# A change to a kernel

A Trainium2 kernel in raw Bass. Each change is traced through the code before it is run; then its result is given, and at the end why.

## The inputs

From the reference program:

~~~python
D_MODEL = 1024
BATCH = 1
SEQ = 256
DEPTH = 2
N_BRANCH = 4
A_HEADS = 4
A_HEAD_DIM = 128
A_WIDTH = A_HEADS * A_HEAD_DIM
IDX_HEADS = 4
IDX_DIM = 64
TOPK_MAX = 256
CB_WIDTH = 512
CB_CONV = 31
CC_WIDTH = 512
CC_CONV = 3
SB_HEADS = 4
SB_HEAD_DIM = 128
SB_WIDTH = SB_HEADS * SB_HEAD_DIM
D_FF = 2816
FFN_CONV = 3
ROPE_THETA = 500000.0
ROT_FRACTION_DIV = 4
BLOCK_Q = 128
NORM_EPS = 1e-6
SPLIT_SIZES = (A_WIDTH, A_WIDTH, A_WIDTH, IDX_HEADS * IDX_DIM, IDX_DIM, IDX_HEADS,
               2 * CB_WIDTH, 3 * CC_WIDTH, 3 * SB_WIDTH, N_BRANCH * D_MODEL)
N_IN = sum(SPLIT_SIZES)
RMS_EPS = 1e-6
Q_BLOCK = 128
MLA_HEADS = 4
MLA_NOPE = 64
MLA_ROPE = 32
MLA_V = 64
MLA_Q_LORA = 256
MLA_KV_LORA = 128
MLA_WIDTH = MLA_HEADS * MLA_V
ROPE_THETA_2 = 10000.0
GDN_HEADS = 4
GDN_DK = 128
GDN_DV = 128
GDN_CONV = 4
GDN_CHUNK = 64
GDN_WIDTH = GDN_HEADS * GDN_DV
MOBA_HEADS = 4
MOBA_DH = 64
MOBA_BLOCK = 256
MOBA_TOPK = 3
MOBA_WIDTH = MOBA_HEADS * MOBA_DH
T5_BUCKETS = 32
def setup_inputs(seed=0):
    out = dict(first_inputs(seed))
    for name, value in second_inputs(seed + 1).items():
        if name != "x":
            out[name + "_2"] = value
    return out
def setup_inputs(seed=0):
    import zlib
    import numpy as np
    out = dict(_drawn_inputs(seed))
    spreads = {}
    factors = {'g_qa': 6.894,
     'g_ka': 6.419,
     'cb_ln_b': 5.441,
     'norm_w_2': 8.0,
     'mla_q_norm_2': 8.0,
     'mla_w_uq_2': 2.901,
     'mla_kv_norm_2': 8.0,
     'gdn_norm_w_2': 8.0,
     't5_table_2': 4.911,
     'final_norm_w_2': 2.782}
    for name, (base, spread) in spreads.items():
        noise = np.random.default_rng([zlib.crc32(name.encode()), seed]).standard_normal(out[name].shape)
        drawn = base * np.exp(spread * noise) if base else spread * noise
        out[name] = __import__('jax').numpy.asarray(drawn.astype(out[name].dtype))
    for name, factor in factors.items():
        out[name] = (out[name] * factor).astype(out[name].dtype)
    return out
~~~

## The kernel

This version passes the check below. Parts that the changes do not touch are left out, as marked.

~~~python
from contextlib import ExitStack
import numpy as np
import concourse.bass as bass
from concourse import mybir
F32 = mybir.dt.float32
F32R = mybir.dt.float32r
I32 = mybir.dt.int32
ALU = mybir.AluOpType
ACT = mybir.ActivationFunctionType
AX = mybir.AxisListType
P = 128
S = 256
# ... lines 13 to 39 left out
MIX_IN = (("glu_b", "chans", 4, 2372), ("glu_a", "chans", 4, 1860), ("idx", "toks", 324, 1536), ("aq", "toks", 512, 0),
          ("ak", "toks", 512, 512), ("av", "toks", 512, 1024), ("sq", "chans", 4, 4420), ("sk", "chans", 4, 4932),
          ("sv", "toks", 512, 5444), ("gc", "chans", 4, 3396), ("xc", "chans", 4, 3908), ("gb", "chans", 4, 2884))
# ... lines 43 to 50 stand in the diff
TWO_PARTS = 40
def mix0(l):
# ... lines 53 to 56 left out
    return mix0(L) + l * TWO_PARTS
CONV_TAPS = [[0], [1], [2], [3], [4], [5, 6], [7], [8], [9], [10], [11, 12], [13], [14], [15], [16], [17, 18], [19], [20],
# ... lines 59 to 78 stand in the diff
    out = {}
    for task, places in plan.items():
# ... lines 81 to 85 left out
class Tasks:
    def __init__(self, **programs):
        self.programs = {n: (g, next(g, None)) for n, g in programs.items()}
    def run(self, steps):
        for task, step in steps:
            g, due = self.programs.get(task, (None, None))
            while due == step:
                due = next(g, None)
            if g:
                self.programs[task] = (g, due)
class Values:
    def __init__(self, sems):
        self.sems, self.table, self.bank, self.left = sems, {}, {}, {}
        self.first = True
        self.begin()
    def begin(self):
        self.count = dict.fromkeys(self.sems, 0)
    def up(self, name):
        self.count[name] += 1
        return self.sems[name], 1
    def now(self, name):
        return self.sems[name], self.count[name]
    def put(self, name, *key):
        self.table[key] = self.now(name)
    def at(self, *key):
        return self.table.get(key, (None, 0)) if self.first else self.table[key]
# ... lines 112 to 117 left out
SEMS = ("hi.a", "lo.v", "first.p", "second.p", "init.v",
        "norm.a", "norm.v", "norm.g", "norm.p", "mix.a", "mix.v", "ffn.a", "ffn.v", "two.a", "two.v",
        "tables.v", "tables.a", "tables.p", "conv.p", "conv.a", "conv.v", "conv.g",
# ... lines 121 to 128 stand in the diff
        def sb(name, shape, dt=F32):
            return ctx.enter_context(nc.sbuf_tensor(name, shape, dt))
        def sem(name):
            return ctx.enter_context(nc.semaphore("s_" + name.replace(".", "_")))
# ... lines 133 to 140 left out
        hhi, hlo = hboth[:, 0], hboth[:, 1]
        cst = sb("cst", [P, NCN])
        par = sb("par", [P, L * NPL])
        onesb = sb("onesb", [P, 128])
# ... lines 145 to 151 stand in the diff
        ptb = sb("ptb", [P, 3, 4, 128])
        pt = [[ptb[:, 0], None], [ptb[:, 1], ptb[:, 2]]]
# ... lines 154 to 166 left out
        def part2(o, n):
            return w2[:, o:o + n]
# ... lines 169 to 174 left out
        def two(ap):
            return ap.rearrange("p (c s) -> p c s", c=2)
        def paired(ap):
            return ap.rearrange("p (c s) -> p s c", c=2)
        def ordered(ap):
            return ap.rearrange("p (u s c) -> p u c s", c=2, s=P)
# ... lines 181 to 186 left out
        def blocks(ap):
            return ap.rearrange("p (t n) -> p t n", t=2)
        def cols(h):
            return slice(h * P, h * P + P)
# ... lines 191 to 215 left out
        F = [(fhi[:, q], flo[:, q]) for q in range(2)]
# ... lines 217 to 219 left out
        yT = c4(part2(18432, 2048))
        gm = part2(20480, 1536)
        bia = c4(part2(22016, 1024))
        toepB, flipB = bufE[:, :], bufC[:, 896:1024]
# ... lines 224 to 232 stand in the diff
        lgm = [bufC[:, :], bufD[:, :]]
        cqT = bufE[:, 0:512].rearrange("p (k s) -> p k s", k=2)
# ... lines 235 to 237 left out
        cv = blocks(gm[:, 1024:1536])
        xw = blocks(part2(18432, 2048))
        mgs, cgs, zs = c4(big[:, 0:2 * S]), c4(big[:, 2 * S:4 * S]), c4(big[:, 4 * S:8 * S])
        qc, kc, vc = (c4(big[:, o * S:(o + 4) * S]) for o in (8, 12, 16))
# ... lines 242 to 253 left out
        qg, WT = vc, kc
        W3, W0 = ([fin[:, i, h] for h in range(2)] for i in range(2))
        Ut = blocks(flat(qc))
# ... lines 257 to 263 stand in the diff
            return st[:, o:o + n]
        def th(ap):
# ... lines 266 to 279 stand in the diff
        V = Values(SEM)
        up, now, put, at = V.up, V.now, V.put, V.at
# ... lines 282 to 309 left out
        def by_k(ap):
            return ap.rearrange("(k p) n -> p k n", p=P)
# ... lines 312 to 340 left out
        def part_raw(j):
            i, k0, k1, c0, c1 = parts[j]
            _, k, n = loads[i]
            return ring[:, i % NSLOT, 0:k * n].rearrange("p (k n) -> p k n", k=k)[:, k0:k1, c0:c1]
# ... lines 345 to 350 stand in the diff
            def take(self, e, kind, *key):
                b = self.turn[kind] % 4 + (4 if kind == "s" else 0)
                self.turn[kind] += 1
                for left in V.left.get(self.held[b], {}).values():
                    e.wait_ge(*left)
                self.held[b], V.bank[key] = key, b
                return banks[b]
        def bank(*key):
            return banks[V.bank.get(key, 0)]
        def leave(name, *key):
            V.left.setdefault(key, {})[name] = now(name)
        def tensor(e):
# ... lines 363 to 367 left out
            def turn(o, i_):
                n = i_.shape[0]
                return e.transpose(o, i_, ident[0:n, 0:n])
            def awake(bk, n):
                for _ in range(n):
                    group(bk[:, 0:P], [(onesb[:, :], onesb[:, :])])
            def low_ready(j):
                e.wait_ge(*at("lo", j))
            def chans(j, held, n, src, k0, opens, closes, mid=None):
                wh, wl = part_of(whi, j), part_of(wlo, j)
                sh, sl = src
                kn = wh.shape[1]
                e.wait_ge(SEM["hi.a"], j + 1)
                for s_ in (sh, sl):
                    for u in range(n):
                        o = held[u // 2][:, (u % 2) * S:(u % 2) * S + S]
                        for k in range(kn):
                            done = e.matmul(o, wh[:, k, cols(u)], paired(s_[:, k0 + k, :]), stop=False, skip_group_check=True,
                                            start=opens and k == 0 and s_ is sh and u % 2 == 0)
                done.then_inc(*up("first.p"))
                if mid:
                    mid()
                low_ready(j)
                for u in range(n):
                    o = held[u // 2][:, (u % 2) * S:(u % 2) * S + S]
                    for k in range(kn):
                        done = e.matmul(o, wl[:, k, cols(u)], paired(sh[:, k0 + k, :]), start=False, stop=closes,
                                        skip_group_check=True)
                done.then_inc(*up("second.p"))
            def toks(j, held, n, src, k0, opens, closes, mid=None):
                wh, wl = part_of(whi, j), part_of(wlo, j)
                sh, sl = src
                kn = wh.shape[1]
                e.wait_ge(SEM["hi.a"], j + 1)
                for u in range(2):
                    for k in range(kn):
                        for s_ in (sh, sl):
                            done = e.matmul(held[u][:, 0:n], s_[:, k0 + k, cols(u)], paired(wh[:, k, 0:n]), stop=False,
                                            start=opens and k == 0 and s_ is sh, skip_group_check=True)
                done.then_inc(*up("first.p"))
                if mid:
                    mid()
                low_ready(j)
                for u in range(2):
                    for k in range(kn):
                        done = e.matmul(held[u][:, 0:n], sh[:, k0 + k, cols(u)], paired(wl[:, k, 0:n]), start=False, stop=closes,
                                        skip_group_check=True)
                done.then_inc(*up("second.p"))
# ... lines 416 to 424 left out
            def last_pairs(j, acc, pairs, tag, l, following):
                for tb in range(2):
                    for n, ((sh, sl), k0, ready) in enumerate(pairs):
                        for nh in range(2):
                            part = j + 2 * n + nh
                            wh, wl = part_of(whi, part), part_of(wlo, part)
# ... lines 431 to 454 left out
            def chans_first(j, held_of, name, l, mid, after):
                held = []
                def products(i, tb, blocks_):
                    wh = part_of(whi, j + i)
# ... lines 459 to 465 left out
                begins = name == "mix" and l == 0
# ... lines 467 to 475 left out
                for i in range(4):
# ... lines 477 to 480 left out
                    wl = part_of(wlo, j + i)
# ... lines 482 to 629 left out
            hh = (hhi, hlo)
            def mix_p(l):
                j = mix0(l)
                side = Tasks(conv=conv_p(l), indexer=indexer_p(l), sparse=sparse_p(l), stick=stick_p(l),
                             **({"tables": tables_p(l)} if l == 0 else {}))
                def between(j):
                    return lambda: side.run(MIX_AT.get(2 * (j - mix0(l)), ()))
                def behind(j):
                    side.run(MIX_AT.get(2 * (j - mix0(l)) + 1, ()))
                for name, kind, n, _ in MIX_IN:
                    if name == "glu_b":
                        chans_first(j, lambda u: ps.take(e, "m", name, l, u), "mix", l, between, behind)
# ... lines 642 to 648 stand in the diff
                        j += 1
# ... lines 650 to 662 stand in the diff
                            behind(j)
                            j += 1
                        put("second.p", name, l, hf)
# ... lines 666 to 673 left out
            def ffn_p(l):
# ... lines 675 to 684 left out
                for i6 in range(6):
                    n = 4 if i6 < 5 else 2
                    for name in ("gate", "up"):
                        if i6 == 0 and name == "gate":
                            chans_first(j, lambda u: ps.take(e, "m", name, l, i6, u), "ffn", l, lambda j: lambda: None,
                                        lambda j: None)
# ... lines 691 to 697 stand in the diff
                        put("second.p", name, l, i6)
                    if i6 == 1:
# ... lines 700 to 704 left out
            def bias_p(l):
                for h in range(4):
                    yield h
                    bk = ps.take(e, "s", "bias", h)
                    e.wait_ge(DMA["bi"], 64)
# ... lines 710 to 718 stand in the diff
                group(bk[:, 8:12], [(onesb[:, :], gv[:, 0])]).then_inc(*up("decay.p"))
                put("decay.p", "gsum", l)
                yield 3
                for tb in range(2):
                    bk = ps.take(e, "s", "gcT", l, tb)
                    if tb == 0:
                        e.wait_ge(*at("edl", "in", l))
                    for h in range(4):
                        done = turn(bk[:, cols(h)], gc[:, tb, h:h + 1].to_broadcast([P, P]))
                    done.then_inc(*up("decay.p"))
                    put("decay.p", "gcT", l, tb)
# ... lines 730 to 738 left out
            def latent_p(l):
# ... lines 740 to 815 left out
            def others_p(l):
                yield 0
                squares_p("others.p", l, qsq, "qc")
                yield 1
                for tb in range(2):
                    scores_p("others.p", l, tb, qc, "A")
                for tb in range(2):
                    yield 2 + tb
                    bk = ps.take(e, "s", "vT", l, tb)
                    e.wait_ge(*at("vc", l))
                    for h in range(4):
                        done = turn(bk[:, cols(h)], vc[:, h, cols(tb)])
                    done.then_inc(*up("others.p"))
                    put("others.p", "vT", l, tb)
                yield 4
                bk = ps.take(e, "s", "egT", l)
                e.wait_ge(*at("egc", l))
                for h in range(4):
                    done = turn(bk[:, cols(h)], egc[:, 1, h:h + 1].to_broadcast([P, P]))
                done.then_inc(*up("others.p"))
                put("others.p", "egT", l)
            def delta_p(l):
# ... lines 838 to 875 left out
                lo, up_ = half_rows
# ... lines 877 to 940 left out
                for p_ in range(2):
# ... lines 942 to 944 left out
                    for j in range(2):
                        for tb in range(2):
                            done = turn(bk[:, j * S + tb * P:j * S + tb * P + P],
                                        rs[:, 0, tb, 2 * p_ + j:2 * p_ + j + 1].to_broadcast([P, P]))
                    done.then_inc(*up("delta.p"))
# ... lines 950 to 956 stand in the diff
                def behind(j):
                    side.run(TWO_AT.get(2 * (j - two0(l)) + 1, ()))
                for name, _, _ in TWO_IN:
                    if name == "kc":
# ... lines 961 to 979 stand in the diff
                acc = {}
                for n, c in enumerate(OUT_ORDER):
                    if n == 2:
                        last_pairs(j, acc, [(hh, 2 * c_, ("fin", l, c_)) for c_ in OUT_ORDER[2:]], "two", l,
# ... lines 984 to 986 left out
                    src, k0 = {0: (W0, 0), 3: (W3, 0)}.get(c, (hh, 2 * c))
# ... lines 988 to 993 left out
            def values_and_gate(j, hv, hg, k0, opens, closes, mid):
                wh, wl = part_of(whi, j), part_of(wlo, j)
                e.wait_ge(SEM["hi.a"], j + 1)
                for half_ in range(2):
                    w_ = (wh, wl)[half_]
                    for u in range(4):
                        for k in range(2):
                            for s_ in ((hhi, hlo) if half_ == 0 else (hhi,)):
                                begins = opens and half_ == 0 and k == 0 and s_ is hhi and u != 3
                                if u < 2:
# ... lines 1004 to 1010 stand in the diff
                        mid()
                        low_ready(j)
# ... lines 1013 to 1021 left out
        def scalar(e):
            cut = [0]
            def split_hi(j):
# ... lines 1025 to 1029 left out
                if j >= NPART:
                    e.wait_ge(SEM["first.p"], j - NPART + 1)
                    e.wait_ge(*at("lo", j - NPART))
                e.activation(part_of(whi, j), part_raw(j), ACT.Copy).then_inc(*up("hi.a"))
# ... lines 1034 to 1037 left out
            def square_a(name, l, x_in, tb):
                for nh in range(2):
# ... lines 1040 to 1043 left out
                    e.activation(flat(sgb[:, 2 * nh:2 * nh + 2]), x[:, tb, 512 * nh:512 * nh + 512], ACT.Square, scale=1.0 / 32,
                                 accum_out=st[:, q:q + 1]).then_inc(*up("norm.a"))
# ... lines 1046 to 1199 left out
            def mix_a(l):
                j = mix0(l)
                side = Tasks(conv=conv_a(l), indexer=indexer_a(l), sparse=sparse_a(l), stick=stick_a(l), short=short_a(l),
# ... lines 1203 to 1258 left out
                for n_b, (key, bi, name, _) in enumerate(BRANCHES):
                    for hf in range(2):
# ... lines 1261 to 1265 left out
                        for i in range(2):
                            bk = bank(name, "gate", l, hf, i)
                            if i == 0:
                                e.wait_ge(*at(name, "gate", l, hf))
                                if n_b or hf:
                                    e.wait_ge(*at("gated", l, 2 * n_b + hf - 1))
# ... lines 1272 to 1279 left out
                        if n_b == 3 and hf == 1:
                            for q in range(2):
                                if q == 0:
                                    e.wait_ge(*at(name, "gate", l, hf))
                                e.wait_ge(*at("merged", l, 3, q))
                                e.activation(split(hhi[:, 2 * q:2 * q + 2]), ordered3(mer1[:, 2 * q:2 * q + 2]), ACT.Copy).then_inc(*up("mix.a"))
# ... lines 1286 to 1291 left out
                for q in range(2, 4):
                    e.wait_ge(*at("merged", l, 3, q))
                    e.activation(split(hhi[:, 2 * q:2 * q + 2]), ordered3(mer1[:, 2 * q:2 * q + 2]), ACT.Copy).then_inc(*up("mix.a"))
# ... lines 1295 to 1298 left out
            def bias_rows():
                e.wait_ge(DMA["sc"], 16)
                e.wait_ge(*at("yd", L - 1))
                for h in range(4):
                    e.dma_start(toepB[:, h * S:(h + 1) * S], a["toep"][h]).then_inc(DMA["bi"], 16)
                e.dma_start(flipB, a["flip"]).then_inc(DMA["fl"], 16)
# ... lines 1305 to 1310 stand in the diff
                    for i in range(4):
                        split_to(j + 4)
                        j += 1
                    for i in range(n // 2):
                        if i == 0:
                            e.wait_ge(*at("gate", l, i6))
                        if i6 == 0:
                            if i == 0:
                                e.wait_ge(*at("gpad", l))
                            for u in range(2):
                                e.activation(two(gpad[:, i, u, 2:258]), sides(bank("gate", l, 0, 2 * i + u))[0],
                                             ACT.Copy).then_inc(*up("ffn.a"))
# ... lines 1323 to 1326 left out
                        e.activation(split(gpad[:, i, :, 2:258]), ordered(bk[:, :]), ACT.Copy).then_inc(*up("ffn.a"))
# ... lines 1328 to 1335 left out
                    for i in range(n // 2):
# ... lines 1337 to 1339 left out
                        e.activation(F[i6 % 2][0][:, 2 * i:2 * i + 2], fy[:, 2 * i:2 * i + 2], ACT.Copy).then_inc(*up("ffn.a"))
# ... lines 1341 to 1344 left out
            def taps_a(l):
                for i, tag in enumerate(("kc", "qc", "vc")):
                    yield i
                    for p_ in range(2):
                        d2 = flat((kc, qc, vc)[i][:, 2 * p_:2 * p_ + 2])
                        e.wait_ge(*at("taps", l, tag, p_))
# ... lines 1351 to 1356 stand in the diff
                e.wait_ge(*at("t4a", l))
                e.activation(t4b, t4a, ACT.Abs).then_inc(*up("decay.a"))
                e.wait_ge(*now("decay.a"))
                e.activation(t4b, t4b, ACT.Exp, scale=-1.0).then_inc(*up("decay.a"))
                e.activation(ebn, bg[:, :, 0:4], ACT.Exp, scale=-1.0).then_inc(*up("decay.a"))
                e.wait_ge(*now("decay.a"))
                e.activation(t4b, t4b, ACT.Ln, bias=1.0).then_inc(*up("decay.a"))
                put("decay.a", "ea", l)
                yield 2
                e.wait_ge(*at("edl", "in", l))
                e.activation(egc, gc, ACT.Exp).then_inc(*up("decay.a"))
                put("decay.a", "egc", l)
                e.activation(edl0, edl0, ACT.Exp).then_inc(*up("decay.a"))
                put("decay.a", "edl", l)
                yield 3
                for tb in range(2):
                    e.wait_ge(*at("Dm", "in", l, tb))
                    e.activation(Dm[:, tb], Dm[:, tb], ACT.Exp).then_inc(*up("decay.a"))
                    put("decay.a", "Dm", l, tb)
            def pair_out_a(l, tag, c0):
                for tb in range(2):
                    bk = bank(tag, "out", l, tb)
                    e.wait_ge(*at(tag, "out", l, tb))
                    e.activation(yT[:, c0:c0 + 2, cols(tb)], heads(bk[:, 0:2 * P], 2), ACT.Copy).then_inc(*up("latent.a"))
                    put("latent.a", tag, "out", "in", l, tb)
                    leave("latent.a", tag, "out", l, tb)
            def latent_a(l):
                yield 0
                for tb in range(2):
                    s0 = 16 + 8 * tb
                    e.wait_ge(*at("m0", "in", l, tb))
                    e.activation(mtmp[:, tb, 0:256], m0[:, tb, 0:256], ACT.Square,
                                 accum_out=st[:, s0:s0 + 1]).then_inc(*up("latent.a"))
# ... lines 1390 to 1436 left out
            def others_a(l):
                yield 0
                squares_a("others.a", l, qc, qsq, "qc")
            def delta_a(l):
                yield 1
                squares_a("delta.a", l, kc, ksq, "kc")
                for lv in range(1, 7):
                    yield 4 + 2 * lv
                    r = half_rows[1] if lv == 6 else slice(0, P)
                    e.wait_ge(*at("M", l, lv))
                    if lv > 1:
                        e.wait_ge(*at("MT", l, lv - 1))
                    else:
                        e.wait_ge(*at("A", l, 1))
                    e.activation(Mm[r], by64(bank("M", l, lv))[r], ACT.Copy).then_inc(*up("delta.a"))
                    put("delta.a", "M", "in", l, lv)
                    leave("delta.a", "M", l, lv)
                yield 18
                e.wait_ge(*at("W", l))
                e.activation(WT[:, :, cols(1)], heads(bank("W", l)[:, :]), ACT.Copy).then_inc(*up("delta.a"))
                leave("delta.a", "W", l)
                put("delta.a", "WT", l)
                for tb in range(2):
                    yield 19 + 2 * tb
                    bk = bank("o", l, tb)
                    e.wait_ge(*at("o", l, tb))
                    e.activation(sqo[:, :, cols(tb)], heads(bk[:, :]), ACT.Square).then_inc(*up("delta.a"))
                    put("delta.a", "osq", l, tb)
                    e.activation(o4[:, :, cols(tb)], heads(bk[:, :]), ACT.Copy).then_inc(*up("delta.a"))
                    leave("delta.a", "o", l, tb)
                put("delta.a", "o4", l)
            def outs_a(l):
                for step, c in enumerate(OUT_ORDER):
# ... lines 1470 to 1478 left out
                    e.activation(dst, yT[:, 2 * c:2 * c + 2], ACT.Copy).then_inc(*up("outs.a"))
                    put("outs.a", "fin", "hi", l, c)
            def two_a(l):
                for k, name in enumerate(("mla_w_uq_2", "mla_w_ukv_2")):
                    src = a[name][l].rearrange("(k p) n -> p k n", p=P) if k == 0 else a[name][l]
# ... lines 1484 to 1490 stand in the diff
                    leave("two.a", *key)
                for n, (name, _, _) in enumerate(TWO_IN):
                    for i in range(4):
                        side.run(TWO_AT.get(2 * (j - two0(l)), ()))
# ... lines 1495 to 1497 left out
                    if name in ("kc", "qc", "vc"):
# ... lines 1499 to 1504 left out
                        if name == "kc":
                            e.wait_ge(*at("z4", l))
                            for c in range(4):
                                e.activation(two(gdp[:, c // 2, c % 2, 3:259]), sides(bank(name, l, c))[0],
                                             ACT.Copy).then_inc(*up("two.a"))
                                put("two.a", "kc_high", l, c)
                        for i in range(2):
# ... lines 1512 to 1518 left out
                            e.wait_ge(*at("taps", l, "kc" if name == "qc" else "qc", i))
                            e.activation(split(gdp[:, i, :, 3:259]), ordered(bk[:, :]), ACT.Copy).then_inc(*up("two.a"))
                            for u in range(2):
                                last_tap(2 * i + u, ordered(bk[:, :])[:, u])
                            put("two.a", "gdp", l, name, i)
                            leave("two.a", name, l, i)
                    elif name == "m0":
# ... lines 1526 to 1532 stand in the diff
                        for i, dst in enumerate((cq, ck)):
                            if i == 0:
                                e.wait_ge(*at(name, "done", l))
                            e.activation(split(dst), ordered(bank(name, l, i)[:, :]), ACT.Copy,
# ... lines 1537 to 1539 left out
                    elif name == "cvg":
                        for tb in range(2):
                            if tb == 0:
                                e.wait_ge(*at(name, "done", l))
                            e.activation(cv[:, tb], bank("cv", l, tb)[:, 0:256], ACT.Copy).then_inc(*up("two.a"))
                            leave("two.a", "cv", l, tb)
                        put("two.a", "cv", l)
                        silu_a(cgs, "cg", l)
                        put("two.a", "cgs", l)
                    elif name == "mg":
# ... lines 1550 to 1555 stand in the diff
                e.wait_ge(*at("z", "done", l))
                for i in range(2):
# ... lines 1558 to 1564 left out
            e.dma_start(posi[:, :], a["pos"]).then_inc(DMA["pos"], 16)
            first_norm_a(0)
            next_rows()
            e.wait_ge(DMA["p"], 16)
# ... lines 1569 to 1581 left out
            for tb in range(2):
                e.wait_ge(*at("xw", tb, 1))
                e.wait_ge(*at("xrs", "out", 0, tb))
                e.activation(xn[:, tb, 512:1024], xw[:, tb, 512:1024], ACT.Copy,
                             scale=st[:, 6 + tb:7 + tb]).then_inc(*up("norm.a"))
                put("norm.a", "y", tb, 1)
                e.wait_ge(*at("y", tb, 1))
                e.dma_start(out[0, tb * P:tb * P + P, 512:1024], xn[:, tb, 512:1024]).then_inc(DMA["out"], 16)
        def vector(e):
# ... lines 1591 to 1679 left out
            def rope_v(name, v, nh, hd, cos, sin, tmp):
                x1, x2 = v[:, :, 0:hd], v[:, :, hd:2 * hd]
                c, s_ = bc(cos, [P, nh, hd]), bc(sin, [P, nh, hd])
# ... lines 1683 to 1761 left out
            def conv_v(l):
# ... lines 1763 to 1817 left out
                hi, lo = F[PAIR["yb"]]
# ... lines 1819 to 1878 left out
            def sparse_v(l):
# ... lines 1880 to 1907 left out
                for tb in range(2):
                    e.wait_ge(*at("ya", "hi", l, tb))
                    hi, lo = F[PAIR["ya"]]
# ... lines 1911 to 1914 left out
            def stick_v(l):
# ... lines 1916 to 1924 left out
                for g in range(2):
                    e.wait_ge(*at("yd", "hi", l, g))
                    hi, lo = F[PAIR["yd"]]
# ... lines 1928 to 1931 left out
            def short_v(l):
# ... lines 1933 to 1952 left out
                hi, lo = F[PAIR["yc"]]
                e.tensor_tensor(lo, yc, hi, ALU.subtract).then_inc(*up(name))
                put(name, "yc", l)
            def mix_v(l):
                j = mix0(l)
                side = Tasks(conv=conv_v(l), indexer=indexer_v(l), sparse=sparse_v(l), stick=stick_v(l), short=short_v(l),
# ... lines 1959 to 2033 left out
            def ffn_v(l):
# ... lines 2035 to 2037 left out
                for i6 in range(6):
# ... lines 2039 to 2050 left out
                                e.tensor_tensor(g2, g2, sides(bank("gate", l, 0, 2 * i + u))[1], ALU.add).then_inc(*up("ffn.v"))
# ... lines 2052 to 2073 left out
                    for i in range(n // 2):
                        y2 = fy[:, 2 * i:2 * i + 2]
                        e.tensor_tensor(split(y2), split(y2), ordered(bank("up", l, i6, i)[:, :]), ALU.mult).then_inc(*up("ffn.v"))
                        leave("ffn.v", "up", l, i6, i)
                        put("ffn.v", "fy", l, i6, i)
                        e.wait_ge(*at("f", "hi", l, i6, i))
                        e.tensor_tensor(F[i6 % 2][1][:, 2 * i:2 * i + 2], y2, F[i6 % 2][0][:, 2 * i:2 * i + 2],
                                        ALU.subtract).then_inc(*up("ffn.v"))
# ... lines 2082 to 2093 left out
            def four_taps(l, i, p_):
                tag, dst, c0 = (("kc", kc, 4), ("qc", qc, 0), ("vc", vc, 8))[i]
                last = [at("gdp", l, tag, p_)] * 2
                for k4 in range(3):
                    for u in range(2):
# ... lines 2099 to 2101 left out
                        e.scalar_tensor_tensor(out=dst[:, c], in0=gdp[:, p_, u, k4:k4 + S], scalar=wv, in1=dst[:, c],
                                               op0=ALU.mult, op1=ALU.add).then_inc(*up("taps.v"))
                        last[u] = now("taps.v")
                put("taps.v", "taps", l, tag, p_)
            def taps_v(l):
# ... lines 2107 to 2116 stand in the diff
                e.wait_ge(*at("ea", l))
                e.scalar_tensor_tensor(out=t4a, in0=t4a, scalar=0.0, in1=t4b, op0=ALU.max, op1=ALU.add).then_inc(*up(name))
# ... lines 2119 to 2127 left out
                e.tensor_tensor(edl0, bk[:, 8:12], gc[:, 0], ALU.subtract).then_inc(*up(name))
# ... lines 2129 to 2131 left out
                for tb in range(2):
# ... lines 2133 to 2136 left out
                    e.tensor_tensor(Dm[:, tb], bank("gcT", l, tb)[:, :], LT[:, tb], ALU.subtract).then_inc(*up(name))
                    leave(name, "gcT", l, tb)
                    put(name, "Dm", "in", l, tb)
            def latent_v(l):
# ... lines 2141 to 2184 left out
            def others_v(l):
# ... lines 2186 to 2188 left out
                e.tensor_scalar(tflat(ss[:, 1]), bank("qc", "sums", l)[:, 0:8], 1e-6, None, ALU.add).then_inc(*up(name))
# ... lines 2190 to 2217 left out
            def delta_v(l):
# ... lines 2219 to 2225 left out
                e.tensor_scalar(tflat(ss[:, 0]), bank("kc", "sums", l)[:, 0:8], 1e-6, None, ALU.add).then_inc(*up(name))
# ... lines 2227 to 2259 left out
                    e.tensor_tensor(heads(dst), heads(bank("kc", "turned", l, tb)[:, :]), bc(by, [P, 4, P], 2),
                                    ALU.mult).then_inc(*up(name))
# ... lines 2262 to 2332 left out
            def outs_v(l):
                for step, c in enumerate(OUT_ORDER):
                    yield step
                    y2 = yT[:, 2 * c:2 * c + 2]
                    if c in (1, 2):
                        hi, lo = hhi[:, 2 * c:2 * c + 2], hlo[:, 2 * c:2 * c + 2]
                    else:
# ... lines 2340 to 2342 left out
                        e.tensor_tensor(y2, y2, g, ALU.mult).then_inc(*up("outs.v"))
                        put("outs.v", tag, "gated", l)
                    e.wait_ge(*at("fin", "hi", l, c))
                    e.tensor_tensor(lo, y2, hi, ALU.subtract).then_inc(*up("outs.v"))
                    put("outs.v", "fin", l, c)
            def two_v(l):
# ... lines 2349 to 2355 stand in the diff
                        side.run(TWO_AT.get(2 * (j - two0(l)), ()))
                        split_to(j + 4)
                        side.run(TWO_AT.get(2 * (j - two0(l)) + 1, ()))
# ... lines 2359 to 2367 left out
                        four_taps(l, ("kc", "qc", "vc").index(name), 0)
# ... lines 2369 to 2379 left out
            e.wait_ge(DMA["p"], 16)
# ... lines 2381 to 2410 left out
        def gpsimd(e):
# ... lines 2412 to 2437 left out
            def mix_g(l):
                side = Tasks(conv=conv_g(l), indexer=indexer_g(l), sparse=sparse_g(l))
# ... lines 2440 to 2471 left out
            def two_g(l):
                side = Tasks(others=others_g(l), delta=delta_g(l), latent=latent_g(l))
# ... lines 2474 to 2532 left out
    def put(name, m):
        o, w = CN[name]
        c[0:m.shape[0], o:o + w] = m
# ... lines 2536 to 2563 left out
    return c, oh, np.ascontiguousarray(np.eye(P, dtype=np.float32)[::-1])
def pack_params(a):
    cols = []
# ... lines 2567 to 2583 left out
def in_pairs(w, *blocks):
    w = w.copy()
    for c0, n in blocks:
        b = w[..., c0:c0 + n]
        w[..., c0:c0 + n] = b.reshape(*b.shape[:-1], n // 2, 2).swapaxes(-1, -2).reshape(b.shape)
    return w
BIGS = ["x", "w_in", "w_oa", "w_ob", "w_oc", "w_od", "w_merge", "w_ffn_gate", "w_ffn_up", "w_ffn_down",
        "w_in_2", "mla_w_uq_2", "mla_w_ukv_2", "w_out_2", "t5_table_2"]
def kernel(**inputs):
    import concourse.bacc as bacc
    from concourse.bass_utils import run_bass_kernel_spmd
# ... lines 2595 to 2603 stand in the diff
    feed["final_w"] = np.ascontiguousarray(np.broadcast_to(h["final_norm_w_2"][None, :], (P, D)))
    feed["params"], feed["gains"] = pack_params(h)
    rows = np.stack([h["g_ffn"][0], h["g_mix"][1], h["g_ffn"][1], h["norm_w_2"][0], h["norm_w_2"][1]])
# ... lines 2607 to 2621 left out
~~~

## The check

Each version is built for the chip and then run in the instruction-level simulator with its race detector on. The run must end, and the outputs must be finite and agree with the reference within bounds. A version can fail by a data race, a semaphore race, a deadlock, NaN or inf, wrong values, a read of memory that it has not written, or a refusal by the build. The simulator fills memory that was never written with NaN and refuses most reads of bytes that still belong to an earlier tile.

## Change 1, to the kernel above

~~~diff
--- before.py
+++ after.py
@@ -43,8 +43,8 @@
 BRANCHES = (("yc", 2, "w_oc", 0), ("yd", 3, "w_od", 1), ("ya", 0, "w_oa", 0), ("yb", 1, "w_ob", 1))
 PAIR = {_key: _q for _key, _, _, _q in BRANCHES}
 BEFORE = {BRANCHES[_n + 2][0]: BRANCHES[_n][2] for _n in range(2)}
-TWO_IN = (("kc", 1192, 1704), ("m0", 0, 424), ("qc", 680, 1192), ("vc", 1704, 2216),
-          ("cqk", 2728, 3240), ("cvg", 3240, 3752), ("mg", 424, 680), ("z", 2216, 2728))
+TWO_IN = (("kc", 1184, 1696), ("qc", 672, 1184), ("m0", 0, 416), ("vc", 1696, 2208),
+          ("cqk", 2728, 3240), ("cvg", 3240, 3752), ("mg", 416, 672), ("z", 2208, 2720))
 OUT_ORDER = (0, 3, 1, 2)
 MIX_PARTS = 48 + 4 * 12 + 8
 FFN_PARTS = 70
@@ -59,20 +59,21 @@
              [21], [22], [23, 24], [25], [26], [27], [28], [29, 30]]
 MIX_PLAN = {
         "tables": [1, 2, 12, 15, 15, 15, 15],
-        "conv": [20, 20, 20, 33, 33, 33, 43, 45, 47, 47, 52, 52, 52, 55, 58, 62, 63, 91, 95, 101, 106, 112, 112, 117,
+        "conv": [20, 20, 20, 33, 33, 33, 43, 45, 47, 47, 52, 52, 52, 55, 58, 62, 63, 91, 98, 101, 106, 112, 112, 117,
         121, 124, 124, 132, 134, 158, 162, 166, 166],
-        "indexer": [28, 51, 67, 67, 67, 67, 67, 67, 80, 80, 80, 80, 80, 88, 104, 105, 105, 105, 105, 107],
+        "indexer": [28, 51, 67, 67, 67, 67, 70, 70, 80, 80, 80, 80, 80, 88, 104, 105, 105, 105, 105, 108],
         "sparse": [42, 42, 42, 59, 78, 85, 85, 94, 101, 102, 109, 121, 135, 140, 146, 149],
         "stick": [100, 105, 107, 113],
         "short": [89, 89, 94, 97],
 }
 TWO_PLAN = {
+        "ba": [4, 7, 8],
         "bias": [5, 5, 5, 6],
-        "taps": [12, 26, 32],
-        "others": [31, 34, 39, 39, 51],
-        "decay": [16, 16, 20, 22],
-        "delta": [26, 27, 29, 29, 32, 32, 35, 36, 37, 39, 41, 44, 44, 46, 46, 48, 49, 50, 51, 52, 53, 60, 63, 64, 64],
-        "latent": [18, 23, 25, 28, 34, 35, 37, 41, 44, 51, 52, 63, 64],
+        "taps": [10, 18, 32],
+        "others": [26, 32, 39, 39, 51],
+        "decay": [8, 8, 9, 10],
+        "delta": [15, 16, 18, 18, 28, 28, 34, 35, 37, 39, 41, 44, 44, 46, 46, 48, 49, 50, 51, 52, 53, 60, 63, 64, 64],
+        "latent": [24, 27, 28, 32, 34, 35, 37, 41, 44, 51, 52, 63, 64],
         "outs": [56, 64, 69, 69],
 }
 def by_place(plan):
@@ -121,8 +122,8 @@
         "indexer.p", "indexer.a", "indexer.v", "indexer.g", "sparse.p", "sparse.a", "sparse.v", "sparse.g",
         "stick.p", "stick.a", "stick.v", "short.a", "short.v", "bias.p", "bias.v", "taps.a", "taps.v",
         "decay.p", "decay.a", "decay.v", "latent.p", "latent.a", "latent.v", "latent.g",
-        "outs.a", "outs.v", "others.p", "others.a", "others.v", "others.g", "delta.p", "delta.a", "delta.v", "delta.g")
-DMAS = ("x0", "x1", "id", "c", "p", "p0", "pos", "tab", "gn", "sc", "bi", "fl", "u", "rg", "fn", "out")
+        "outs.a", "outs.v", "ba.p", "ba.a", "ba.v", "others.p", "others.a", "others.v", "others.g", "delta.p", "delta.a", "delta.v", "delta.g")
+DMAS = ("x0", "x1", "id", "c", "p", "p0", "pos", "tab", "gn", "sc", "bi", "fl", "u", "rg", "ba", "fn", "out")
 def build(nc, a, out):
     ctx = ExitStack()
     with ctx:
@@ -145,7 +146,10 @@
         mhalf = sb("mhalf", [P, 1])
         x = sb("x", [P, 2, D])
         xn = sb("xn", [P, 2, D])
-        st = sb("st", [P, 512])
+        st = sb("st", [P, 320])
+        wba = sb("wba", [P, 64])
+        bhi = sb("bhi", [P, 64], F32R)
+        blo = sb("blo", [P, 64], F32R)
         sgb = sb("sgb", [P, 4, S])
         rowg = sb("rowg", [P, D])
         tab = sb("tab", [32, 4])
@@ -224,9 +228,10 @@
         gdp = part2(8192 + 5120, 1036).rearrange("p (r c s) -> p r c s", r=2, c=2)
         wuq = bufD[:, 0:768].rearrange("p (k n) -> p k n", k=2)
         wukv = bufC[:, 0:512]
-        gs = xn[:, :, 744:1000].rearrange("p t (a d) -> p t a d", a=2)
+        gs = xn[:, :, 736:992].rearrange("p t (a d) -> p t a d", a=2)
+        rows8 = part2(23040, S)[0:8]
         m0 = xn[:, :, 0:416]
-        mtmp = xn[:, :, 424:1024]
+        mtmp = xn[:, :, 416:1024]
         qm = [heads(b[:, 0:384]) for b in (bufA, bufB)]
         km = [heads(b[:, 384:768]) for b in (bufA, bufB)]
         vm = [bufA[:, 768:1024], bufB[:, 768:1024]]
@@ -257,7 +262,7 @@
         Sst = [gs[:, h // 2, h % 2] for h in range(4)]
         o4 = yT[:, 2:6]
         ksq, qsq, sqo = c4(bufJ[:, :]), c4(bufJ[:, :]), c4(bufI[:, :])
-        cell_at = [160]
+        cell_at = [144]
         def cell(n):
             o = cell_at[0]
             cell_at[0] += n
@@ -266,14 +271,14 @@
             return ap.rearrange("p (t h) -> p t h", t=2)
         def tflat(ap):
             return ap.rearrange("p t h -> p (t h)")
-        bg = xn[:, :, 416:424]
+        bg = st[:, 128:144].rearrange("p (t n) -> p t n", t=2)
         ebn, gv, gc, egc = (th(cell(8)) for _ in range(4))
         edl0, cw1 = (cell(4) for _ in range(2))
         ss, rs = (cell(16).rearrange("p (q t h) -> p q t h", q=2, t=2) for _ in range(2))
         pk, nk, r3 = (th(cell(8)) for _ in range(3))
         ea = cell(4)
         t4a, t4b = th(cell(8)), th(cell(8))
-        assert cell_at[0] <= 512
+        assert cell_at[0] <= 320
         SEM = {n: sem(n) for n in SEMS}
         DMA = {n: sem("dma_" + n) for n in DMAS}
         s_slot = [sem(f"slot{i}") for i in range(NSLOT)]
@@ -345,6 +350,13 @@
         def part_of(buf, j):
             _, k0, k1, c0, c1 = parts[j]
             return buf[:, j % NPART, 0:(k1 - k0) * (c1 - c0)].rearrange("p (k n) -> p k n", k=k1 - k0)
+        class Held:
+            def __init__(self, *begins):
+                self.begins, self.begun = begins, {}
+            def __getitem__(self, i):
+                if i not in self.begun:
+                    self.begun[i] = self.begins[i]()
+                return self.begun[i]
         class Banks:
             def __init__(self):
                 self.turn, self.held = {"m": 0, "s": 0}, [None] * 8
@@ -642,7 +654,7 @@
                         j += 4
                         put("second.p", name, l)
                         continue
-                    held = [ps.take(e, "s" if name == "glu_a" else "m", name, l, i) for i in range(2)]
+                    held = Held(*(lambda i=i: ps.take(e, "s" if name == "glu_a" else "m", name, l, i) for i in range(2)))
                     for i in range(4):
                         (chans if kind == "chans" else toks)(j, held, n, hh, 2 * i, i == 0, i == 3, between(j))
                         behind(j)
@@ -650,13 +662,13 @@
                     put("second.p", name, l)
                 for key, _, name, q in BRANCHES:
                     for hf in range(2):
-                        held = [ps.take(e, "m", name, "gate", l, hf, i) for i in range(2)]
+                        held = Held(*(lambda i=i: ps.take(e, "m", name, "gate", l, hf, i) for i in range(2)))
                         for i in range(4):
                             chans(j, held, 4, hh, 2 * i, i == 0, i == 3, between(j))
                             behind(j)
                             j += 1
                         put("second.p", name, "gate", l, hf)
-                        held = [ps.take(e, "m", name, l, hf, i) for i in range(2)]
+                        held = Held(*(lambda i=i: ps.take(e, "m", name, l, hf, i) for i in range(2)))
                         e.wait_ge(*at(key, l))
                         for i in range(2):
                             chans(j, held, 4, F[q], 2 * i, i == 0, i == 1, between(j))
@@ -691,7 +703,7 @@
                             j += 4
                             put("second.p", name, l, i6)
                             continue
-                        held = [ps.take(e, "m" if i6 else "s", name, l, i6, i) for i in range((n + 1) // 2)]
+                        held = Held(*(lambda i=i: ps.take(e, "m" if i6 else "s", name, l, i6, i) for i in range(2)))
                         for i in range(4):
                             chans(j, held, n, hh, 2 * i, i == 0, i == 3)
                             j += 1
@@ -710,9 +722,28 @@
                     e.wait_ge(DMA["fl"], 16)
                     group(bk[:, 0:S], [(flipB, toepB[:, h * S:(h + 1) * S])]).then_inc(*up("bias.p"))
                     put("bias.p", "bias", h)
+            def ba_p(l):
+                yield 1
+                bk = ps.take(e, "s", "ba", l)
+                wh, wl = (b[:, :].rearrange("p (k n) -> p k n", k=8) for b in (bhi, blo))
+                e.wait_ge(*at("ba", "lo", l))
+                for k in range(8):
+                    for w_, s_ in ((wh, hhi), (wh, hlo), (wl, hhi)):
+                        done = e.matmul(bk[0:8, 0:S], w_[:, k, :], paired(s_[:, k, :]), start=k == 0 and w_ is wh and s_ is hhi,
+                                        stop=k == 7 and w_ is wl)
+                done.then_inc(*up("ba.p"))
+                put("ba.p", "ba", "done", l)
             def decay_p(l):
+                yield 0
+                bk = ps.take(e, "s", "bg", l)
+                e.wait_ge(*at("rows8", l))
+                for tb in range(2):
+                    done = turn(bk[:, 8 * tb:8 * tb + 8], rows8[:, cols(tb)])
+                done.then_inc(*up("decay.p"))
+                put("decay.p", "bg", l)
                 yield 2
                 bk = ps.take(e, "s", "gsum", l)
+                awake(bk, 6)
                 e.wait_ge(*at("gv", l))
                 for tb in range(2):
                     group(bk[:, 4 * tb:4 * tb + 4], [(con("tri"), gv[:, tb])])
@@ -950,7 +981,7 @@
                     put("delta.p", "ors", l, p_)
             def two_p(l):
                 j = two0(l)
-                side = Tasks(others=others_p(l), decay=decay_p(l), delta=delta_p(l), latent=latent_p(l),
+                side = Tasks(ba=ba_p(l), others=others_p(l), decay=decay_p(l), delta=delta_p(l), latent=latent_p(l),
                              **({"bias": bias_p(l)} if l == 0 else {}))
                 def between(j):
                     return lambda: side.run(TWO_AT.get(2 * (j - two0(l)), ()))
@@ -961,19 +992,19 @@
                         chans_first(j, lambda u: ps.take(e, "m", name, l, u), "two", l, between, behind)
                         j += 4
                     elif name == "cvg":
-                        heldv = [ps.take(e, "m", "cv", l, i) for i in range(2)]
-                        heldg = ps.take(e, "m", "cg", l)
+                        heldv = Held(*(lambda i=i: ps.take(e, "m", "cv", l, i) for i in range(2)))
+                        heldg = Held(lambda: ps.take(e, "m", "cg", l))
                         for i in range(4):
                             values_and_gate(j, heldv, heldg, 2 * i, i == 0, i == 3, between(j))
                             behind(j)
                             j += 1
                     else:
-                        held = [ps.take(e, "s" if name == "m0" else "m", name, l, i) for i in range(1 if name == "mg" else 2)]
+                        held = Held(*(lambda i=i: ps.take(e, "m", name, l, i) for i in range(2)))
                         for i in range(4):
                             if name == "m0":
-                                toks(j, held, 424, hh, 2 * i, i == 0, i == 3, between(j))
+                                toks(j, held, 416, hh, 2 * i, i == 0, i == 3, between(j))
                             else:
-                                chans(j, held, 2 * len(held), hh, 2 * i, i == 0, i == 3, between(j))
+                                chans(j, held, 2 if name == "mg" else 4, hh, 2 * i, i == 0, i == 3, between(j))
                             behind(j)
                             j += 1
                     put("second.p", name, "done", l)
@@ -1004,7 +1035,7 @@
                                     done = e.matmul(hv[u][:, 0:256], s_[:, k0 + k, cols(u)], paired(w_[:, k, 0:256]), start=begins,
                                                     stop=closes and half_ == 1, skip_group_check=True)
                                 else:
-                                    done = e.matmul(hg[:, (u - 2) * S:(u - 2) * S + S], w_[:, k, cols(u)], paired(s_[:, k0 + k, :]),
+                                    done = e.matmul(hg[0][:, (u - 2) * S:(u - 2) * S + S], w_[:, k, cols(u)], paired(s_[:, k0 + k, :]),
                                                     start=begins, stop=closes and half_ == 1, skip_group_check=True)
                     if half_ == 0:
                         done.then_inc(*up("first.p"))
@@ -1305,6 +1336,7 @@
             def ffn_a(l):
                 if l == L - 1:
                     bias_rows()
+                    load_ba(0)
                 j = ffn0(l)
                 for i6 in range(6):
                     n = 4 if i6 < 5 else 2
@@ -1351,6 +1383,19 @@
                         e.activation(d2, d2, ACT.Silu).then_inc(*up("taps.a"))
                         put("taps.a", tag, "half", l, p_)
                     put("taps.a", tag, l)
+            def load_ba(l):
+                e.dma_start(wba[:, :].rearrange("p (k n) -> p k n", k=8),
+                            by_k(a["w_in_2"][l])[:, :, 2720:2728]).then_inc(DMA["ba"], 16)
+            def ba_a(l):
+                yield 0
+                e.wait_ge(DMA["ba"], 16 * (l + 1))
+                e.activation(bhi[:, :], wba[:, :], ACT.Copy).then_inc(*up("ba.a"))
+                put("ba.a", "ba", "hi", l)
+                yield 2
+                e.wait_ge(*at("ba", "done", l))
+                e.activation(two(rows8), ordered(bank("ba", l)[0:8, 0:S])[:, 0], ACT.Copy).then_inc(*up("ba.a"))
+                put("ba.a", "rows8", l)
+                leave("ba.a", "ba", l)
             def decay_a(l):
                 yield 0
                 e.activation(ea, prm("alog", l), ACT.Exp).then_inc(*up("decay.a"))
@@ -1484,7 +1529,7 @@
                     e.dma_start((wuq[:, :, :], wukv[:, :])[k], src).then_inc(DMA["u"], 16)
                 next_rows("two", l)
                 j = two0(l)
-                side = Tasks(taps=taps_a(l), others=others_a(l), decay=decay_a(l), delta=delta_a(l), latent=latent_a(l),
+                side = Tasks(ba=ba_a(l), taps=taps_a(l), others=others_a(l), decay=decay_a(l), delta=delta_a(l), latent=latent_a(l),
                              outs=outs_a(l))
                 def silu_a(dst, *key):
                     e.activation(split(dst), ordered(bank(*key)[:, :]), ACT.Silu).then_inc(*up("two.a"))
@@ -1526,7 +1571,7 @@
                         for tb in range(2):
                             if tb == 0:
                                 e.wait_ge(*at(name, "done", l))
-                            e.activation(xn[:, tb, 0:424], bank(name, l, tb)[:, 0:424], ACT.Copy).then_inc(*up("two.a"))
+                            e.activation(m0[:, tb], bank(name, l, tb)[:, 0:416], ACT.Copy).then_inc(*up("two.a"))
                             put("two.a", "m0", "in", l, tb)
                             leave("two.a", name, l, tb)
                     elif name == "cqk":
@@ -1550,6 +1595,9 @@
                         e.wait_ge(*at(name, "done", l))
                         silu_a(mgs, "mg", l, 0)
                         put("two.a", "mgs", l)
+                if l == 0:
+                    e.wait_ge(*at("ba", "lo", l))
+                    load_ba(1)
                 if l == L - 1:
                     e.wait_ge(*at("mla", "out", "in", l, 1))
                     e.dma_start(bufA, a["final_w"]).then_inc(DMA["fn"], 16)
@@ -2107,10 +2155,19 @@
                 for i in range(3):
                     yield i
                     four_taps(l, i, 1)
+            def ba_v(l):
+                yield 0
+                e.wait_ge(*at("ba", "hi", l))
+                e.tensor_tensor(blo[:, :], wba[:, :], bhi[:, :], ALU.subtract).then_inc(*up("ba.v"))
+                put("ba.v", "ba", "lo", l)
             def decay_v(l):
                 name = "decay.v"
                 yield 0
-                e.wait_ge(*at("m0", "in", l, 1))
+                e.wait_ge(*at("bg", l))
+                e.tensor_copy(bg, blocks(bank("bg", l)[:, 0:16])).then_inc(*up(name))
+                put(name, "bg", "in", l)
+                leave(name, "bg", l)
+                e.wait_ge(*now(name))
                 e.tensor_tensor(t4a, bg[:, :, 4:8], bc(prm("dtb", l), [P, 2, 4]), ALU.add).then_inc(*up(name))
                 put(name, "t4a", l)
                 yield 1
@@ -2349,7 +2406,7 @@
                 e.memset(gdp[:, :, :, 0:3], 0.0).then_inc(*up("two.v"))
                 put("two.v", "z4", l)
                 j = two0(l)
-                side = Tasks(taps=taps_v(l), others=others_v(l), decay=decay_v(l), delta=delta_v(l), latent=latent_v(l),
+                side = Tasks(ba=ba_v(l), taps=taps_v(l), others=others_v(l), decay=decay_v(l), delta=delta_v(l), latent=latent_v(l),
                              outs=outs_v(l), **({"bias": bias_v(l)} if l == 0 else {}))
                 for name, _, _ in TWO_IN:
                     for i in range(4):
@@ -2595,9 +2652,7 @@
     h = {k: np.asarray(v) for k, v in inputs.items()}
     feed = {n: np.ascontiguousarray(h[n]) for n in BIGS}
     feed["w_in"] = in_pairs(feed["w_in"], *((c0, n) for _, kind, n, c0 in MIX_IN if kind == "toks"))
-    w = feed["w_in_2"]
-    feed["w_in_2"] = in_pairs(np.concatenate([w[..., 0:416], w[..., 2720:2728], w[..., 416:2720], w[..., 2728:]], -1),
-                              (0, 424), (3240, 256))
+    feed["w_in_2"] = in_pairs(feed["w_in_2"], (0, 416), (3240, 256))
     for n in ("w_merge", "w_ffn_down", "w_out_2"):
         feed[n] = in_pairs(feed[n], (0, 512), (512, 512))
     feed["pos"] = np.ascontiguousarray(h["positions"][0].reshape(2, P).T)
~~~

### Trace

**Step 1. The diff, hunk by hunk.**
- `TWO_IN`: new column ranges, and qc now comes before m0.
- Plans: some conv and indexer places move; `"ba"` is new; taps, others, decay, delta and latent move.
- `SEMS`/`DMAS`: `ba.p`, `ba.a`, `ba.v` and a DMA `ba`.
- SBUF: `st` 512 to 320; `wba`, `bhi`, `blo` of 64 columns each.
- Views: `gs` and `mtmp` shift by 8, `rows8` is new in `w2`, `bg` moves to `st[:,128:144]`, cells start at 144.
- `Held`: banks are taken on first access, at every `held` site.
- m0 moves to "m" banks with width 416.
- `ba_p`, `ba_a`, `ba_v`, `load_ba`; `decay_p` and `decay_v` step 0.
- Host: the weight columns stay in place and pairs cover (0,416) and (3240,256).

**Step 2. Columns.** The ranges are m0 0..416, mg 416..672, qc 672..1184, kc 1184..1696, vc 1696..2208, z 2208..2720, ba 2720..2728, cqk 2728..3240, cvg 3240..3752. They tile without a gap. The old concat put columns 2720:2728 at 416:424, which the old bg read; `load_ba` reads `2720:2728`. Is the interleave consistent? toks reads `paired(wh[:, k, 0:n])`, n=416, halves of 208, matching `in_pairs (0, 416)`. The ba weights are stationary and read in natural order, and their columns are unpaired. Both agree.

**Step 3. Space.** `st` loses 192 floats, 768 bytes. The three new tiles add 3*64*4 = 768 bytes. The net is zero. Cells: 32+8+32+24+4+16 = 116, and 144+116 = 260, under 320. Does another user touch `st` at 128..159 or above 319? Printed uses include columns 6, 7 and 16 upward; others are left out. `rows8 = part2(23040, S)` starts exactly where `bia` (22016+1024) ends, so it does not overlap the printed views. The width of `w2` is left out.

**Step 4. Held.** Does late taking change the bank order? In `chans` with n=4, `held[u // 2]` touches 0 then 1 before `mid()`, so no side task takes between. With n=2 (mg, last ffn group) only `held[0]` is touched, as the old counts gave. `toks` touches `held[0]`, `held[1]`. In `values_and_gate`, u runs 0,1,2,3: hv[0], hv[1], then `hg[0]`; the old order was the same. `lambda i=i` fixes i, while `name`, `l`, `hf` and `i6` do not change before first access. The waits inside `take` now stand after the `hi.a` wait, but before the first matmul into that bank. The order closes.

**Step 5. "m" banks in two.** kc takes four, qc slots 0,1; m0 2,3; vc 0,1; cqk 2,3; cv 0,1; cg 2; mg 3; z 0,1. The scalar side, for kc together with the vector side, handles each name in `TWO_IN` order (z after the loop), and the banks are left before the reuse, so no wait points forward.

**Step 6. ba operands.** `wh` is [128,8,8], so `w_[:, k, :]` is [128,8] and the moving operand is 256 columns: output `bk[0:8, 0:256]`, inside one 2 KiB bank. Three products times eight k: start is true only for k=0, wh, hhi; stop for k=7, wl. Identity tests hold because the tuples carry the same objects. The group is opened once, as the Trainium skill's PSUM page asks of an accumulation group. Output column is s*2+c; `ordered(...)[:,0]` gives [8,2,128], the shape of `two(rows8)`. Token order is restored.

**Step 7. Transposes.** `rows8[:, cols(tb)]` is [8,128], `turn` uses `ident[0:8,0:8]`, and the output is [128,8] at columns 0..7 and 8..15. `blocks(...[:, 0:16])` is [128,2,8], matching `bg`. Columns 4:8 feed `t4a` and 0:4 feed `ebn`, as before. The vector engine reads PSUM and writes SBUF, which is legal.

**Step 8. Synchronisation of ba, layer 0.** DMA `ba` reaches 16, then ACT writes `bhi` and increments `ba.a`. DVE waits on `ba hi` and writes `blo`. PE waits on `ba lo`, at a value that follows bhi as well. ACT waits on `ba done`, writes `rows8`; PE waits on `rows8`, then DVE waits on `bg`. DVE waits on `now(name)` after the copy before it reads `bg`, so the same-engine read-after-write that the Trainium skill's VectorE page warns about is covered. ACT's read of `bg` follows `t4a`, a later count of the same semaphore.

**Step 9. Layer 1 reuse.** Can `load_ba(1)` overwrite `wba` early? It waits on `at("ba", "lo", l)`; blo is then finished, and DVE had waited on the bhi write. Can ACT rewrite `bhi` while layer 0 matmuls read it? ACT already waited on layer 0 `ba done`. DVE's new `blo` waits on the new `ba hi`, which is behind that wait. `rows8` is rewritten after layer 1's `ba done`, whose matmuls follow the layer 0 transposes on PE, and the TensorE page gives matmuls completion in program order. The DMA semaphore has one transfer in flight, waits 16 then 32. All close.

**Step 10. Places and deadlock.** kc covers places 0..7, qc 8..15, m0 16..23, vc 24..31. ba runs at 4, 7, 8. PE at 7 needs ACT and DVE at 4. At 8, ACT runs ba step 2 (needs PE at 7), then decay 0; DVE decay 0 needs PE's transposes at 8, which need `rows8` from ACT at 8, earlier in its list than its own `t4a` wait. DVE decay 1 needs `ea` from ACT's step 0, which needs only `t4a`. PE at 9 needs `gv` (8). PE at 10 needs `edl in` (DVE, 9), which needs gsum (PE, 9). No cycle. `awake(bk, 6)` writes the gsum bank before its real groups, on the same engine, and each later group restarts its columns.

**Step 11. hhi/hlo completeness at place 7.** Are all eight k present when `ba_p` reads them? Place 7 follows the fourth kc part, and kc reads k 0..7. The body of `chans_first` is left out, but the four parts cover both token halves.

**Step 12. Taps.** Place 10 finishes kc pair 1; qc's gdp write, after place 15, waits on `taps kc`. Place 18 finishes qc, and vc's write comes after 31. Place 32 finishes vc. The order holds. `others` at 26 has qc. `ksq` and `qsq` share `bufJ`: kc squares at 16 and qc squares at 26 keep their old order, though the guarding waits in `squares_a` are left out. Delta steps 4 and 5 move to 28, ahead of vc; their bodies are partly left out. Printed uses of vc are in others at step 2 onward, place 39.

**Step 13. m0, gs, latent.** m0 is written to xn 0:416 after place 23, and latent 0 at 24 waits on `m0 in`. `gs` stays at offset 320 of `mtmp` (736-416, formerly 744-424), so their relative overlap is unchanged.

**Step 14. Weighing.** No printed line fails. What remains is the width of `w2`, hidden `st` columns, and hidden waits around the moved delta and conv steps, where a race would be the likeliest fault. The riskiest new access is `rows8` and its handoff, closed by `e.wait_ge(*at("rows8", l))` and `e.wait_ge(*at("ba", "done", l))`. The forecast is a pass.

Verdict before the run: it passes the check (chance of passing: 77 in 100).

### Result

The version passed the check. It also gave the right result on a Trainium2 chip.

## Why change 1 passed

A near version deadlocked:

~~~text
DeadlockException: Deadlock detected!
simulate(): machine quiescent with 19 timeline(s) still parked — deadlock:
  core 0 I-13362: parked on SemWait { wait: SyncWait { sync_type: semaphore, id: 141, ant_name: Some("s_decay_v"), wait_mode: sem_ge_imm, wait_value: Some(8), wait_reg: None }, receive_overhead_ns: 8 }
  core 0 I-16945: parked on SemWait { wait: SyncWait { sync_type: semaphore, id: 139, ant_name: Some("s_decay_p"), wait_mode: sem_ge_imm, wait_value: Some(3), wait_reg: None }, receive_overhead_ns: 11 }
[cut]
~~~

From that version to this one:

~~~diff
--- before.py
+++ after.py
@@ -1000,5 +1000,5 @@
                             j += 1
                     else:
-                        held = Held(*(lambda i=i: ps.take(e, "s" if name == "qc" else "m", name, l, i) for i in range(2)))
+                        held = Held(*(lambda i=i: ps.take(e, "m", name, l, i) for i in range(2)))
                         for i in range(4):
                             if name == "m0":
~~~

The place most easily broken is which bank family qc holds. Its first part takes both banks before `between(j)` runs place 8, and keeps them accumulating to place 15. In between, PE also runs decay: `"decay": [8, 8, 9, 10]` takes "s" banks for `bg`, `gsum` and two `gcT`. `take` rotates over four: `b = self.turn[kind] % 4 + (4 if kind == "s" else 0)`, and waits for what the previous holder left.

In the near version qc used "s". The order was qc 0, qc 1, bg, gsum, gcT 0, so the first `gcT` met qc 0's bank. That bank is left by scalar only after qc is done, while qc's remaining matmuls stand behind this wait on the same PE queue. The message fits: `s_decay_p` stuck at a wait for 3 is likely the wait for the first `gcT` (bg 1, gsum 2, gcT 3), and `s_decay_v` at 8 is likely scalar's wait for `Dm`. The PE wait itself is not among the lines shown.

Here `ps.take(e, "m", name, l, i)` keeps qc off the rotation. ba, bg, gsum and gcT 0 fill four "s" turns, and gcT 1 reuses ba's bank, left at place 8. The deciding rule comes from the code: a bank held across side tasks must not come round again before its own products finish.

The trace in hindsight. The forecast was right. Step 10 came nearest: it walked decay through places 8, 9 and 10 and found no cycle in the data waits. It never counted "s" turns, though, and step 5 counted only "m" banks without asking why qc must be there, so the main risk went unclosed. Recounts agree: 116 cells ending at 260, 768 bytes removed and added, `gs` at offset 320. Steps 11 and 12 leaned on left-out bodies of `chans_first`, `squares_a` and delta; step 10 did too, for where `gv` and `edl in` are put. The pass in the simulator and the right chip result settle the doubts on the width of `w2`, hidden `st` columns and the moved delta and conv steps for this version.

To carry over. When an accumulation's bank family, or the places of side tasks run between its parts, change, list the takes of that family in queue order and check that none comes round to a bank still accumulating. Tracing data waits alone does not show this cycle.
